# A change to a kernel

A Trainium2 kernel in raw Bass. Each change is traced through the code before it is run; then its result is given, and at the end why.

## The inputs

From the reference program:

~~~python
D_MODEL = 1024
BATCH = 1
SEQ = 256
DEPTH = 1
DEC_BATCH = 8
DEC_SEQ = 8
PAST_LEN = 2048
PAGE_SIZE = 128
GLA_HEADS = 4
GLA_DK = D_MODEL // 8
GLA_DV = D_MODEL // 4
GLA_KEY = GLA_HEADS * GLA_DK
GLA_VAL = GLA_HEADS * GLA_DV
GATE_RANK = 16
GATE_NORMALIZER = 16.0
GLA_CHUNK = 64
RMS_EPS = 1e-6
POOL_GROUPS = 4
POOL_WIDTH = D_MODEL // 2
POOL_GC = POOL_WIDTH // POOL_GROUPS
POOL_WINDOWS = (2, 4, 8, 16)
POOL_WMAX = 16
POOL_BUF = POOL_WMAX - 1
N_EXPERTS = 32
TOP_K = 4
D_FF = D_MODEL
SWIGLU_LIMIT = 7.0
GLU_ALPHA = 1.702
MOE_BLOCK = 128
LN_EPS = 1e-5
DEEPNORM_ALPHA = (2.0 * DEPTH) ** 0.25
DEEPNORM_BETA = (8.0 * DEPTH) ** -0.25
IN_SIZES = (GLA_KEY, GLA_KEY, GLA_VAL, GATE_RANK, GLA_VAL, POOL_WIDTH, D_MODEL, D_MODEL)
N_IN = sum(IN_SIZES)
kernel_name = 'gla_pool_gated_moe_deepnorm_step'
~~~

The reference program's inputs, by name, type and shape:

~~~text
x_prompt: float32 [1, 256, 1024]
x_sample: float32 [8, 8, 1024]
state_gla: float32 [1, 8, 4, 128, 256]
state_pool: float32 [1, 8, 15, 512]
w_in: float32 [1, 1024, 5648]
w_gk2: float32 [1, 16, 512]
b_gk: float32 [1, 512]
gla_norm_w: float32 [1, 256]
w_branch_gla: float32 [1, 1024, 1024]
w_pool_grp: float32 [1, 4, 128, 128]
pool_scale: float32 [1, 512]
w_branch_pool: float32 [1, 512, 1024]
b_gates: float32 [1, 2048]
w_out: float32 [1, 1024, 1024]
ln1_g: float32 [1, 1024]
ln1_b: float32 [1, 1024]
w_router: float32 [1, 1024, 32]
b_router: float32 [1, 32]
w_gu: float32 [1, 32, 1024, 2048]
b_gu: float32 [1, 32, 2048]
w_down: float32 [1, 32, 1024, 1024]
b_down: float32 [1, 32, 1024]
ln2_g: float32 [1, 1024]
ln2_b: float32 [1, 1024]
~~~

## The kernel

This version passes the check below. Parts that the changes do not touch are left out, as marked.

~~~python
from contextlib import ExitStack
import concourse.bass as bass
from concourse import mybir
D = 1024
KC = D // 128
NP, B, L = 256, 8, 8
NS = B * L
NT = NP + NS
HEADS, DK, DV = 4, 128, 256
C = 64
PBUF = 15
WMAX = 16
# ... lines 13 to 28 left out
MIX_UNITS = ([("k", i) for i in range(2)] + [("q", i) for i in range(2)] + [("v", i) for i in range(4)]
             + [(kind, i) for i in range(4) for kind in ("g", "ga")]
             + [("u", i) for i in range(2)] + [("ba", i) for i in range(4)] + [("gb", i) for i in range(4)]
             + [("bb", i) for i in range(2)]
# ... lines 33 to 35 left out
NMIX = len(MIX_UNITS)
UP_UNITS, DOWN_UNITS = KC, KC // 2
EXP_UNITS = UP_UNITS + DOWN_UNITS
COL0 = {"q": 0, "k": 512, "v": 1024, "lr": 2048, "g": 2064, "u": 3088, "ga": 3600, "gb": 4624}
PRODUCTS = ([("xt", i) for i in range(KC)] + [("k", i) for i in range(4)] + [("lr",), ("cols",)] + [("q", 0)]
            + [("gk", i) for i in range(4)] + [("q", i) for i in range(1, 4)] + [("bgt",)]
# ... lines 42 to 52 stand in the diff
            + [("rk",), ("cnt",), ("gwt",)])
NO = {p: n for n, p in enumerate(PRODUCTS)}
LAST_USE = [len(range(i, len(PRODUCTS), 8)) for i in range(8)]
def unit_at(n):
    if n < UP_UNITS:
        return True, 0, n
# ... lines 59 to 65 left out
NCST = 0
for _name, _n in (("ident", 128), ("ones", 128), ("pmask", 128), ("smask", 64), ("upto", 128),
                  ("iota64", 64), ("iota32", 32), ("bmask", B), ("rcnt", 64)):
    CST[_name] = (NCST, _n)
    NCST += _n
def constants():
    import numpy as np
    c = np.zeros((128, NCST), np.float32)
# ... lines 74 to 78 left out
    put("ident", p[:, None] == i)
    put("ones", 1.0)
    put("pmask", (p[:, None] // C == i // C) & (p[:, None] <= i))
    j = np.arange(64)
    put("smask", (p[:, None] // L == j // L) & (p[:, None] <= j))
# ... lines 84 to 86 left out
    put("bmask", p[:, None] // L == np.arange(B))
# ... lines 88 to 90 left out
    starts[:, :, 0:NP:C] = 0.0
    starts[:, :, NP:NT:L] = 0.0
# ... lines 93 to 96 left out
XT = 0
QR = 2560
KR = 3840
# ... lines 100 to 102 left out
BB = 7680
# ... lines 104 to 106 left out
KLT = 13312
OT = 14848
WRT = GA2 + 640
SP = 17408
SS = 19456
G = 21504
SO = 24064
RMS = SO + 2048
CONST = 26624
BGU = CONST + NCST
# ... lines 117 to 120 left out
ARENA = MISC + 64
# ... lines 122 to 145 left out
def build(nc, x_p, x_s, state_gla, state_pool, w_in, w_gk2, b_gk, gla_norm_w, w_bgla, w_grp, pool_scale,
          w_bpool, b_gates, w_out, ln1_g, ln1_b, w_router, b_router, w_gu, b_gu, w_down, b_down, ln2_g, ln2_b,
          c_cols, c_starts, c_lists, y_p, y_s, ngp, npp, ngs, nps):
# ... lines 149 to 154 left out
    with ExitStack() as ctx:
        def sem(name):
            return ctx.enter_context(nc.semaphore(name))
        f32r = mybir.dt.float32r
        with nc.sbuf_tensor("arena_r", [128, ARENA], f32r) as ar_r, \
                nc.sbuf_tensor("ring_r", [128, MORE_AT, UNIT], f32r) as ring_r:
            pass
        ar = ctx.enter_context(nc.sbuf_tensor("arena", [128, ARENA], f32))
# ... lines 163 to 166 left out
        ps = [ctx.enter_context(nc.psum_tensor(f"bank{i}", [128, 512], f32)) for i in range(8)]
        def reg(at, n, *dims, p=128, p0=0):
            v = ar[p0:p0 + p, at:at + n]
            if len(dims) == 1:
                v = v.rearrange("p (a b) -> p a b", a=dims[0])
            if len(dims) == 2:
                v = v.rearrange("p (a b c) -> p a b c", a=dims[0], b=dims[1])
            return v
        def cst(name, p=128, n=None):
            at, full = CST[name]
            return ar[0:p, CONST + at:CONST + at + (n or full)]
        ident = cst("ident")
        def reg_r(at, n, dim):
            return ar_r[:, at:at + n].rearrange("p (a b) -> p a b", a=dim)
        xt = (reg_r(XT, KC * NT, KC),
# ... lines 182 to 188 stand in the diff
        ke = reg(KE, HEADS * NT, HEADS)
        bb = reg(BB, HEADS * NT, HEADS)
        ee = reg(EE, HEADS * NT, HEADS)
        xr = reg(VR, 3 * D, 3)
        v = xr
        klt = reg(KLT, 3 * 512, 3)
# ... lines 195 to 201 left out
        sp_st = reg(SP, 2 * 4 * DV, 2, 4)
        ss_st = [reg(SS, B * DV, B), reg(SO, B * DV, B)]
        gs = reg(G, 8 * NT, 8)
        ga = [reg(QE + (2 + i) * NT, NT) if i < 6 else reg(GA2 + (i - 6) * NT, NT) for i in range(8)]
        gb = reg(OT, 8 * NT, 8)
        klm = reg(KR, B * DK, B, p=NS)
        po = reg(KR, 4 * NT, 4)
        up_pad = reg(BB, 4 * (PBUF + NP), 4)
        us_pad = reg(KLT, 4 * B * (PBUF + L), 4, B)
        spb = reg(SP, 512, p=B * PBUF)
        wgrp = reg(SP + 512, 512, 4)
        wrt = reg(WRT, 256, KC)
        pool_out_p = ar[0:PBUF, SP + 1024:SP + 1536]
        pool_out_s = ar[0:NS, SS:SS + 512]
        ln1 = (reg(KR, D), reg(BB, D))
        ln2 = (reg(LN2, D), reg(LN2 + D, D))
        wlr = reg(KE, KC * 16, KC)
        wgk2 = ar[0:16, KE + 128:KE + 640]
        lrt = ar[0:16, KE + 640:KE + 960]
        rows = ar[0:26, KE + 960:KE + 1088]
        bgu_rows = ar[0:NE, G:G + 2048]
        bdn_rows = ar[0:NE, BDR:BDR + D]
        gwt = ar[0:NE, GWT:GWT + NT]
        bgu = reg(BGU, 512, 16)
# ... lines 226 to 230 left out
        xgt = reg(XGT, 1024, KC)
        onehot = reg(OH, 3 * 128, 3)
        onehot_w = reg(OHW, 3 * 128, 3)
        actt = reg(ACTT, 512, KC)
        g1 = reg(G1, 512, KC)
        u1 = reg(U1, 512, KC)
        sg = reg(SG, 512, KC)
# ... lines 238 to 247 left out
        lists = ar[0:1, LISTS:LISTS + 2 * NID]
        found = ar[0:1, LISTS + 2 * NID:LISTS + 4 * NID]
# ... lines 250 to 256 left out
        sm = reg(MISC + 30, 3 * TOPK, 3)
        rsum = reg(MISC + 42, 3)
        top24 = ar[0:1, LISTS + 4 * NID:LISTS + 4 * NID + RANKS]
        low = ar[0:1, LISTS + 4 * NID + RANKS:LISTS + 4 * NID + 2 * RANKS]
        filled = [sem(f"slot{i}_filled") for i in range(SLOTS)]
# ... lines 262 to 267 stand in the diff
        starts_in = sem("starts_in")
        ss_in = [sem(f"ss_in{i}") for i in range(HEADS)]
        x_again = sem("x_again")
        late_in = sem("late_in")
        ln1_in = sem("ln1_in")
# ... lines 273 to 278 left out
        xt_ready = sem("xt_ready")
# ... lines 280 to 294 left out
        v_ready = sem("v_ready")
        sig_ready = sem("sig_ready")
        g_ready = sem("g_ready")
        at_ready = sem("at_ready")
        klt_ready = sem("klt_ready")
# ... lines 300 to 307 left out
        u_ready = sem("u_ready")
        pb_ready = sem("pb_ready")
        po_ready = sem("po_ready")
        pg_ready = sem("pg_ready")
        pool_out_ready = sem("pool_out_ready")
        gb_ready = sem("gb_ready")
# ... lines 314 to 347 left out
        def full(name):
            n = NO[name]
            return bank_full[n % 8], n // 8 + 1
        def freed(name):
            return bank_free[NO[name] % 8]
        def bank(name):
            return ps[NO[name] % 8]
# ... lines 355 to 360 left out
        for kind, i in MIX_UNITS:
# ... lines 362 to 365 left out
            elif kind == "bb":
# ... lines 367 to 370 left out
        for n, (kind, i) in enumerate(MIX_UNITS[:NSPLIT - 2]):
            for half in range(2):
                if kind == "v":
                    p = ("v", i, 2)
                elif MIX_UNITS[n + 2][0] == "bb":
# ... lines 376 to 379 left out
        def parts(n):
            chunks = 4 if MIX_UNITS[n][0] == "bb" else KC
# ... lines 382 to 388 left out
        FREE_AFTER = ([None] * MORE + [("gb", 7)] * 2 + [LAST[u] for u in MIX_UNITS[-8:-4]] + [LAST[("bb", 1)]] * 2
# ... lines 390 to 403 left out
        def by_chunk(view, t):
            if t == 0:
                return view[:, :, 0:NP].rearrange("p h (c i) -> p h c i", i=C)
            return view[:, :, NP:NT].rearrange("p h (c i) -> p h c i", i=L)
        block = ctx.enter_context(nc.Block())
        @block.sync
        def _(sp):
# ... lines 411 to 419 stand in the diff
                    at = 0
                    for vec, count in ((b_gates, 16), (b_gk, 4), (gla_norm_w, 2), (pool_scale, 4)):
                        sp.dma_start(rows[at:at + count, :], vec[0, :].rearrange("(c p) -> c p", p=128)).then_inc(small_in, 16)
                        at += count
                if n >= RING:
                    sp.wait_ge(*full(LAST[MIX_UNITS[n - RING]]))
                dst = ring[:, n % RING, :]
                if kind in COL0:
                    src = w_in[0, :, COL0[kind] + 256 * i:COL0[kind] + 256 * (i + 1)]
                    sp.dma_start(dst.rearrange("p (c n) -> p c n", c=KC),
                                 src.rearrange("(c p) n -> p c n", p=128)).then_inc(filled[n % RING], 16)
                elif kind == "bb":
                    src = w_bpool[0, :, 512 * i:512 * (i + 1)]
                    sp.dma_start(dst.rearrange("p (c n) -> p c n", c=4),
                                 src.rearrange("(c p) n -> p c n", p=128)).then_inc(filled[n % RING], 16)
                else:
                    w = w_bgla if kind == "ba" else w_out
                    src = w[0, :, 256 * i:256 * (i + 1)]
                    sp.dma_start(dst.rearrange("p (c n) -> p c n", c=KC),
                                 src.rearrange("(c p) n -> p c n", p=128)).then_inc(filled[n % RING], 16)
            def load_unit(is_up, e, j, pos):
                s = POSITIONS[pos]
                dst = slot_view(pos)
                if is_up:
                    src = w_gu[0, ds(e, 1), j * 128:(j + 1) * 128, :].rearrange("e p n -> p (e n)")
                    sp.dma_start(dst, src).then_inc(filled[s], 16)
                else:
                    src = w_down[0, ds(e, 1), j * 256:(j + 1) * 256, :].rearrange("e (c p) n -> p (e c) n", p=128)
                    sp.dma_start(dst.rearrange("p (c n) -> p c n", c=2), src).then_inc(filled[s], 16)
            def next_unit(n, m=None):
# ... lines 450 to 453 left out
                sp.wait_ge(up_used if was_up else down_used, count)
                is_up, e, j = unit_at(n)
                load_unit(is_up, e if m is None else m * PERIOD + e, j, n % SLOTS)
            sp.wait_ge(stored_s, 16 * HEADS)
            sp.wait_ge(stored_p, 16 * HEADS)
            sp.wait_ge(po_ready, 5)
            sp.wait_ge(stored, 16 * 2)
            sp.wait_ge(late_in, 16 * (3 + B))
            for n in range(SLOTS):
                if n >= MORE:
                    sp.wait_ge(*full(FREE_AFTER[n]))
# ... lines 465 to 468 left out
            with sp.Fori(0, (NE - 3) // PERIOD) as loop:
                m = sp.snap(loop)
# ... lines 471 to 474 left out
            sp.wait_ge(lists_ready, 1)
            count = sp.value_load(n_later[0:1, 0:1], min_val=0, max_val=RANKS)
            with sp.If(count > 0):
                with sp.Fori(0, count) as b:
                    e = sp.value_load(later[0:1, 1, ds(b, 1)], min_val=0, max_val=NE - 1)
                    sp.wait_ge(down_used, b * DOWN_UNITS + NE * DOWN_UNITS)
                    for j in range(EXP_UNITS):
                        load_unit(j < UP_UNITS, e, j if j < UP_UNITS else j - UP_UNITS, j)
            for t, (t0, n) in enumerate(TILES):
                sp.wait_ge(y_final, 2 * t + 2)
                dst = y_p[0, t0:t0 + n, :] if t < 2 else y_s.rearrange("b s d -> (b s) d")
                sp.dma_start(dst, y[0:n, t, :]).then_inc(y_stored, 16)
            sp.wait_ge(y_stored, 16 * 3)
            sp.wait_ge(stored_s, 16 * 4)
# ... lines 489 to 494 stand in the diff
            def load_states(h):
                pool.dma_start(ss_st[h % 2], state_gla[0, :, h, :, :].rearrange("b d v -> d b v"))\
                    .then_inc(ss_in[h], 16)
            load_states(0)
            load_states(1)
# ... lines 500 to 512 left out
            pool.dma_start(nps[0, :, 0:PBUF - L, :], state_pool[0, :, L:PBUF, :]).then_inc(stored, 16)
            pool.wait_ge(pool_out_ready, 2)
            pool.dma_start(npp[0, 0, :, :], pool_out_p).then_inc(stored, 16)
            for b in range(B):
                pool.dma_start(nps[0, b, PBUF - L:PBUF, :], pool_out_s[b * L:(b + 1) * L, :]).then_inc(late_in, 16)
            pool.wait_ge(late_in, 16 * (3 + B))
            pool.wait_ge(*full(("ba", 7)))
            for t, (t0, n) in enumerate(TILES):
                src = x_p[0, t0:t0 + n, :] if t < 2 else x_s.rearrange("b s d -> (b s) d")
                pool.dma_start(xr[0:n, t, :], src).then_inc(x_again, 16)
# ... lines 523 to 528 stand in the diff
            pool.dma_start(ln2[0], ln2_g[0:1, :].broadcast_to([128, D])).then_inc(ln2_in, 16)
            pool.dma_start(ln2[1], ln2_b[0:1, :].broadcast_to([128, D])).then_inc(ln2_in, 16)
            pool.wait_ge(stored, 16 * 2)
        @block.tensor
        def _(pe):
            mm = nc.tensor.matmul
            def claim(name):
                n = NO[name]
                if n >= 8:
                    pe.wait_ge(bank_free[n % 8], n // 8)
                return ps[n % 8]
# ... lines 540 to 542 left out
            def weights_times(kind, i, rhs, chunks=KC, per_unit=2, between=None):
                n = UNIT_NO[(kind, i // per_unit)]
                w = parts(n)[1:]
                split(n, (i % per_unit) * 2 // per_unit)
                o = claim((kind, i))
                f0 = (i % per_unit) * 128
                for c in range(chunks):
                    if between is not None:
                        between(c)
                    for a, b in THREE:
# ... lines 553 to 569 stand in the diff
                for a, b in THREE:
                    last = mm(o[:, 0:NT], wlr_parts[a][:, c, :], xt[b][:, c, :],
                              start=c == 0 and a + b == 0, stop=c == KC - 1 and a == 1)
            last.then_inc(full(("lr",))[0], 1)
            o = claim(("cols",))
            nc.tensor.transpose(o[:, 0:26], rows, ident[0:26, 0:26]).then_inc(full(("cols",))[0], 1)
            weights_times("q", 0, xt)
            pe.wait_ge(lr_ready, 1)
            for i in range(4):
                o = claim(("gk", i))
                mm(o[:, 0:NT], wgk2[:, i * 128:(i + 1) * 128], lrt, start=True, stop=True)\
                    .then_inc(full(("gk", i))[0], 1)
            for i in range(1, 4):
                weights_times("q", i, xt)
            pe.wait_ge(bgu_in, 16)
            o = claim(("bgt",))
            for c in range(16):
                last = nc.tensor.transpose(o[:, c * NE:(c + 1) * NE], bgu_rows[:, c * 128:(c + 1) * 128],
                                           ident[0:NE, 0:NE])
            last.then_inc(full(("bgt",))[0], 1)
            def tokens_times(kind, j, t, acts):
                w = unit(kind, j).rearrange("p (c n) -> p c n", c=KC)
                t0 = TILES[t][0]
                o = claim((kind, j, t))
                for c in range(KC):
                    last = mm(o[:, 0:256], acts[c][:, t0:t0 + 128], w[:, c, :], start=c == 0, stop=c == KC - 1)
                last.then_inc(full((kind, j, t))[0], 1)
            def samples_times(kind, s, acts, counted=None):
                name = (kind + "s", s)
                o = claim(name)
                for c in range(KC):
                    if counted is not None:
                        pe.wait_ge(counted, c + 1)
                    for side in range(2):
                        w = unit(kind, 2 * s + side).rearrange("p (c n) -> p c n", c=KC)
                        last = mm(o[side * NS:(side + 1) * NS, 0:256], acts[c][:, NP:NT], w[:, c, :],
                                  start=c == 0, stop=c == KC - 1)
                last.then_inc(full(name)[0], 1)
            for j in range(4):
# ... lines 609 to 611 left out
                for t in range(3):
                    t0 = (0, 128, NT - 128)[t]
                    o = claim(("v", j, t))
                    for c in range(KC):
                        for a, b in THREE:
                            last = mm(o[:, 0:256], xt[a][:, c, t0:t0 + 128], w[b][:, c, :],
                                      start=c == 0 and a + b == 0, stop=c == KC - 1 and a == 1)
                    last.then_inc(full(("v", j, t))[0], 1)
            pe.wait_ge(qk_ready, 4)
            for t, (t0, n) in enumerate(TILES):
                o = claim(("a", t))
                for h in range(HEADS):
                    last = mm(o[0:n, h * n:(h + 1) * n], ke[:, h, t0:t0 + n], qe[:, h, t0:t0 + n], start=True, stop=True)
                last.then_inc(full(("a", t))[0], 1)
            for t, (t0, n) in enumerate(TILES):
                o = claim(("kt", t))
# ... lines 628 to 644 stand in the diff
                    def one(b):
                        s0 = NP + b * L
                        mm(outs[vc][:, s0:s0 + L], ss_st[h % 2][:, b, vc * 128:(vc + 1) * 128],
# ... lines 648 to 654 stand in the diff
                    f0 = h * DV + vc * 128
                    for t, (t0, n) in enumerate(TILES):
                        mm(o[:, t0:t0 + n], v[0:n, t, f0:f0 + 128], at_[0:n, t, h * n:(h + 1) * n],
                           start=False, stop=False, skip_group_check=True)
                    for c in range(1, NP // C):
                        last = mm(o[:, c * C:(c + 1) * C], sp_st[:, h % 2, c - 1, vc * 128:(vc + 1) * 128],
                                  q[:, h, c * C:(c + 1) * C], start=False, stop=c == NP // C - 1,
# ... lines 662 to 664 left out
                for i in range(4):
                    o = claim(("kvs", h, i))
                    for half in range(2):
                        last = mm(o[:, half * DV:(half + 1) * DV], klm[:, 2 * i + half, :],
                                  v[0:NS, 2, h * DV:(h + 1) * DV], start=True, stop=True)
                    last.then_inc(full(("kvs", h, i))[0], 1)
                weights_times("ga", 2 * h, xt)
                weights_times("ga", 2 * h + 1, xt)
                pe.wait_ge(sq_ready, 2 * h + 2)
                o = claim(("rms", h))
                for vc in range(2):
                    last = mm(o[:, 0:NT], cst("ones"), sq[:, vc, :], start=vc == 0, stop=vc == 1)
                last.then_inc(full(("rms", h))[0], 1)
            for i in range(4):
                weights_times("u", i, xt)
            pe.wait_ge(o_split, 2)
            for i in range(8):
                weights_times("ba", i, o_parts)
            pe.wait_ge(late_in, 48)
            o = claim(("pb",))
            for g in range(4):
                last = nc.tensor.transpose(o[:, g * 120:(g + 1) * 120], spb[:, g * 128:(g + 1) * 128],
                                           ident[0:120, 0:120])
            last.then_inc(full(("pb",))[0], 1)
            pe.wait_ge(u_ready, 4)
            o = claim(("up",))
            for g in range(4):
                last = nc.tensor.transpose(o[0:PBUF, g * 128:(g + 1) * 128], up_pad[:, g, NP:NP + PBUF], ident)
            last.then_inc(full(("up",))[0], 1)
            pe.wait_ge(po_ready, 1)
            o = claim(("us",))
# ... lines 696 to 707 stand in the diff
            def turn_h(t, h_count, ht_count):
                t0, n = TILES[t]
                for half in range(2):
                    pe.wait_ge(h_ready, h_count + half)
                    o = claim(("ht", t, half))
                    for c in range(4):
                        f0 = (4 * half + c) * 128
                        last = nc.tensor.transpose(o[:, c * n:(c + 1) * n], hrow[0:n, t, f0:f0 + 128], ident[0:n, 0:n])
                    last.then_inc(full(("ht", t, half))[0], 1)
                o = claim(("lg", t))
                pe.wait_ge(ht_ready, ht_count)
                for c in range(KC):
                    last = mm(o[0:n, 0:NE], ot[:, c, t0:t0 + n], wrt[:, c, :], start=c == 0, stop=c == KC - 1)
# ... lines 721 to 733 left out
            o = claim(("rk",))
            for t, (t0, n) in enumerate(TILES):
                for s in range(t):
                    mm(o[:, t * NE:(t + 1) * NE], cst("ones"), msk[:, s, :], start=s == 0, stop=False)
                last = mm(o[:, t * NE:(t + 1) * NE], cst("upto", p=n), msk[0:n, t, :], start=t == 0, stop=True)
            last.then_inc(full(("rk",))[0], 1)
            o = claim(("cnt",))
            for t, (t0, n) in enumerate(TILES):
                last = mm(o[0:1, 0:NE], cst("ones", p=n, n=1), msk[0:n, t, :], start=t == 0, stop=t == 2)
            last.then_inc(full(("cnt",))[0], 1)
            def gather(pair_count):
                pe.wait_ge(onehot_ready, pair_count)
                for c in range(KC):
                    for t, (t0, n) in enumerate(TILES):
                        last = mm(ps[6 + c // 4][:, (c % 4) * 128:(c % 4 + 1) * 128], hrow[0:n, t, c * 128:(c + 1) * 128],
                                  onehot[0:n, t, :], start=t == 0, stop=t == 2)
                last.then_inc(gathered, 1)
            def turn_slots(pair_count):
                pe.wait_ge(onehot_w_ready, pair_count)
                for t, (t0, n) in enumerate(TILES):
                    last = nc.tensor.transpose(ps[5][:, t0:t0 + n], onehot_w[0:n, t, :], ident[0:n, 0:n])
# ... lines 755 to 862 left out
        def _(act):
# ... lines 864 to 877 left out
            for c in range(KC):
                act.wait_ge(*full(("xt", c)))
                A(xt[0][:, c, :], bank(("xt", c))[:, 0:NT], ACT.Copy).then_inc(xt_high, 1)
# ... lines 881 to 884 left out
            A(wlr_parts[0].rearrange("p c (r n) -> p c r n", n=16), wlr.unsqueeze(2).broadcast_to([128, KC, 8, 16]), ACT.Copy)                .then_inc(wlr_high, 1)
            high_part(1, 0)
            high_part(1, 1)
            for i in range(4):
                act.wait_ge(*full(("k", i)))
                A(k[:, i, :], bank(("k", i))[:, 0:NT], ACT.Copy).then_inc(freed(("k", i)), 1)
                high_after(("k", i))
            act.wait_ge(*full(("lr",)))
            A(lrt, bank(("lr",))[0:16, 0:NT], ACT.Copy).then_inc(lr_ready, 1)
            act.wait_ge(lr_ready, 1)
            act.sem_inc(freed(("lr",)), 1)
# ... lines 896 to 900 left out
            act.sem_inc(qk_in, 1)
# ... lines 902 to 904 left out
            act.wait_ge(xt_ready, KC)
# ... lines 906 to 913 left out
            A(qe[:, :, :], bb[:, :, :], ACT.Exp, scale=1.0 / 16).then_inc(exp_ready, 1)
            A(ke[:, :, :], bb[:, :, :], ACT.Exp, scale=-1.0 / 16).then_inc(exp_ready, 1)
# ... lines 916 to 919 left out
            for t, (t0, n) in enumerate(TILES):
                act.wait_ge(*full(("kt", t)))
                A(klt[0:n, t, :], bank(("kt", t))[0:n, :], ACT.Copy).then_inc(klt_ready, 1)
            act.wait_ge(klt_ready, 3)
            for t in range(3):
                act.sem_inc(freed(("kt", t)), 1)
            for name in PRODUCTS[NO[("v", 0, 0)]:NO[("v", 3, 2)] + 1]:
                act.wait_ge(freed(name), NO[name] // 8 + 1)
            act.sem_inc(v_ready, 1)
            for h in range(HEADS):
                for i in (2 * h, 2 * h + 1):
                    act.wait_ge(*full(("g", i)))
                    A(gs[:, i, :], bank(("g", i))[:, 0:NT], ACT.Sigmoid).then_inc(sig_ready, 1)
# ... lines 933 to 935 left out
                for vc in range(2):
                    act.wait_ge(*full(("o", h, vc)))
                    A(sq[:, vc, :], bank(("o", h, vc))[:, 0:NT], ACT.Square).then_inc(sq_ready, 1)
                    A(ot[:, 2 * h + vc, :], bank(("o", h, vc))[:, 0:NT], ACT.Copy).then_inc(freed(("o", h, vc)), 1)
                for i in (2 * h, 2 * h + 1):
                    act.wait_ge(*full(("ga", i)))
                    A(ga[i], bank(("ga", i))[:, 0:NT], ACT.Sigmoid, bias=cols[:, i:i + 1])\
# ... lines 943 to 947 left out
                A(rms, bank(("rms", h))[:, 0:NT], ACT.Sqrt, bias=eps_rms, scale=1.0 / DV)\
                    .then_inc(freed(("rms", h)), 1)
            act.wait_ge(freed(("ga", 7)), NO[("ga", 7)] // 8 + 1)
            act.sem_inc(ga_ready, 1)
# ... lines 952 to 955 left out
            for i in range(4):
                act.wait_ge(*full(("u", i)))
                A(up_pad[:, i, PBUF:], bank(("u", i))[:, 0:NP], ACT.Copy)
                A(us_pad[:, i, :, PBUF:], bank(("u", i))[:, NP:NT].rearrange("p (b s) -> p b s", s=L), ACT.Copy)\
                    .then_inc(u_ready, 1)
                high_after(("u", i))
            act.wait_ge(u_ready, 4)
            for i in range(4):
                act.sem_inc(freed(("u", i)), 1)
            for i in range(8):
                high_after(("ba", i))
            for name, dst, n in ((("up",), pool_out_p, PBUF), (("us",), pool_out_s, NS)):
                act.wait_ge(*full(name))
                A(dst, bank(name)[0:n, :], ACT.Copy).then_inc(pool_out_ready, 1)
# ... lines 970 to 985 stand in the diff
                    act.wait_ge(*full(("ht", t, half)))
                    A(ot[:, 4 * half:4 * half + 4, t0:t0 + n],
                      bank(("ht", t, half))[:, 0:4 * n].rearrange("p (c n) -> p c n", n=n), ACT.Copy)\
                        .then_inc(ht_ready, 1)
            for i, t in enumerate(ORDER):
# ... lines 991 to 995 left out
                for half in range(2):
                    act.sem_inc(freed(("ht", t, half)), 1)
# ... lines 998 to 1052 left out
        def _(dve):
# ... lines 1054 to 1064 left out
            def low_after(p):
                for n, half in AFTER.get(p, ()):
                    low_part(n, half)
            V.memset(eps_rms, RMS_EPS)
            V.memset(eps_ln, LN_EPS)
            for c in range(KC):
                dve.wait_ge(*full(("xt", c)))
                dve.wait_ge(xt_high, c + 1)
                V.tensor_tensor(xt[1][:, c, :], bank(("xt", c))[:, 0:NT], xt[0][:, c, :], ALU.subtract)\
                    .then_inc(xt_ready, 1)
# ... lines 1075 to 1078 left out
            V.tensor_tensor(wlr_parts[1].rearrange("p c (r n) -> p c r n", n=16),
                            wlr.unsqueeze(2).broadcast_to([128, KC, 8, 16]),
                            wlr_parts[0].rearrange("p c (r n) -> p c r n", n=16), ALU.subtract).then_inc(wlr_ready, 1)
            dve.wait_ge(xt_ready, KC)
            for c in range(KC):
                dve.sem_inc(freed(("xt", c)), 1)
            low_part(1, 0)
            low_part(1, 1)
            for i in range(4):
                low_after(("k", i))
            dve.wait_ge(*full(("cols",)))
            V.tensor_copy(cols, bank(("cols",))[:, 0:26]).then_inc(freed(("cols",)), 1)
            dve.wait_ge(freed(("cols",)), NO[("cols",)] // 8 + 1)
            low_after(("q", 0))
            for i in range(4):
                dve.wait_ge(*full(("gk", i)))
                V.tensor_scalar(bb[:, i, :], bank(("gk", i))[:, 0:NT], cols[:, 16 + i:17 + i], None, ALU.add)\
                    .then_inc(freed(("gk", i)), 1)
            for i in range(4):
                dve.wait_ge(freed(("gk", i)), NO[("gk", i)] // 8 + 1)
            V.scalar_tensor_tensor(ee[:, :, :], bb[:, :, :], -1.0, bb[:, :, :], ALU.mult, ALU.max).then_inc(z_ready, 1)
            for i in range(1, 4):
                low_after(("q", i))
            dve.wait_ge(soft_ready, 1)
            link(V.scalar_tensor_tensor(bb[:, :, :], bb[:, :, :], 0.0, ee[:, :, :], ALU.min, ALU.subtract))
            dve.wait_ge(starts_in, 32)
            link(V.tensor_tensor_scan(reg(EE, HEADS * NT), starts, reg(BB, HEADS * NT), 0.0, ALU.mult, ALU.add))
            for t, n in ((0, C), (1, L)):
                cum, dif, rest = by_chunk(ee, t), by_chunk(bb, t), by_chunk(bl, t)
                shape = list(cum.shape)
# ... lines 1109 to 1128 stand in the diff
                for h in range(HEADS):
                    last = V.copy_predicated(at_[0:n, t, h * n:(h + 1) * n], m, bank(("a", t))[0:n, h * n:(h + 1) * n])
                last.then_inc(at_ready, 1)
            dve.wait_ge(at_ready, 3)
            for t in range(3):
# ... lines 1134 to 1145 stand in the diff
                    name = ("kv", h, c % 2)
                    src = bank(name)[:, (c // 2) * DV:(c // 2 + 1) * DV]
                    dve.wait_ge(*full(name))
                    if c == 0:
                        V.tensor_copy(sp_st[:, h % 2, 0, :], src).then_inc(sp_ready, 1)
                    else:
                        dve.wait_ge(sp_ready, 4 * h + c)
                        V.scalar_tensor_tensor(sp_st[:, h % 2, c, :], sp_st[:, h % 2, c - 1, :], dec[:, h, c:c + 1],
                                               src, ALU.mult, ALU.add).then_inc(sp_ready, 1)
# ... lines 1155 to 1166 stand in the diff
                    ins = V.scalar_tensor_tensor(ss_st[h % 2][:, b, :], ss_st[h % 2][:, b, :], dec[:, h, 4 + b:5 + b],
                                                 bank(name)[:, (b % 2) * DV:(b % 2 + 1) * DV], ALU.mult, ALU.add)
                    if b % 2:
                        ins.then_inc(freed(name), 1)
                for i in range(4):
                    name = ("kvs", h, i)
                    dve.wait_ge(freed(name), NO[name] // 8 + 1)
                dve.sem_inc(ss_ready, 1)
                for i in (2 * h, 2 * h + 1):
                    low_after(("ga", i))
                dve.wait_ge(freed(("rms", h)), NO[("rms", h)] // 8 + 1)
                link(V.reciprocal(rms, rms))
                for vc in range(2):
                    dve.wait_ge(freed(("o", h, vc)), NO[("o", h, vc)] // 8 + 1)
                    i = 2 * h + vc
                    dve.wait_ge(freed(("g", i)), NO[("g", i)] // 8 + 1)
                    last = V.scalar_tensor_tensor(ot[:, i, :], ot[:, i, :], cols[:, 20 + vc:21 + vc], rms,
                                                  ALU.mult, ALU.mult)
                link(last)
                V.tensor_tensor(ot[:, 2 * h:2 * h + 2, :], ot[:, 2 * h:2 * h + 2, :], gs[:, 2 * h:2 * h + 2, :],
                                ALU.mult).then_inc(ot_ready, 1)
            V.memset(up_pad[:, :, 0:PBUF], 0.0).then_inc(pads_zero, 1)
            for half in range(2):
                dve.wait_ge(o_high, half + 1)
                V.tensor_tensor(o_parts[1][:, 4 * half:4 * half + 4, :], ot[:, 4 * half:4 * half + 4, :],
# ... lines 1192 to 1197 stand in the diff
                V.tensor_tensor(ga[i], ga[i], bank(("ba", i))[:, 0:NT], ALU.mult)\
                    .then_inc(freed(("ba", i)), 1)
                low_after(("ba", i))
            dve.wait_ge(*full(("pb",)))
            V.tensor_copy(us_pad[:, :, :, 0:PBUF].rearrange("p g b r -> p (g b) r"),
# ... lines 1203 to 1211 stand in the diff
                ws = reg(at + PBUF + NP, B * (PBUF + L), B)
                win.append((reg(at, PBUF + NP), ws))
            for g in range(4):
                cp, cs = up_pad[:, g, :], us_pad[:, g, :, :]
                lo = 0
                for s in range(g + 1):
# ... lines 1218 to 1220 left out
                    V.tensor_tensor(np_[:, lo:], cp[:, lo:], cp[:, lo - step:PBUF + NP - step], ALU.add)
                    link(V.tensor_tensor(ns_[:, :, lo:], cs[:, :, lo:], cs[:, :, lo - step:PBUF + L - step], ALU.add))
                    cp, cs = np_, ns_
                w = 2.0 ** -(g + 1)
                at = CST["rcnt"][0] + CONST + 16 * g
                link(V.tensor_tensor(win[(g + 1) % 2][0][:, 0:16], cp[:, PBUF:PBUF + 16], ar[:, at:at + 16], ALU.mult))
                V.tensor_tensor(po[:, g, 0:16], win[(g + 1) % 2][0][:, 0:16], up_pad[:, g, PBUF:PBUF + 16], ALU.subtract)
                V.scalar_tensor_tensor(po[:, g, 16:NP], cp[:, PBUF + 16:], w, up_pad[:, g, PBUF + 16:], ALU.mult,
                                       ALU.subtract)
                V.scalar_tensor_tensor(po[:, g, NP:NT].rearrange("p (b s) -> p b s", s=L), cs[:, :, PBUF:], w,
# ... lines 1231 to 1237 stand in the diff
                dve.wait_ge(pg_high, g + 1)
                V.scalar_tensor_tensor(pg[1][:, g, :], bank(("grp", g))[:, 0:NT], cols[:, 22 + g:23 + g], pg[0][:, g, :],
                                       ALU.mult, ALU.subtract).then_inc(pg_ready, 1)
# ... lines 1241 to 1246 stand in the diff
                ins = V.tensor_tensor(gb[:, i, :], gb[:, i, :], bank(("bb", i))[:, 0:NT], ALU.mult)
                ins.then_inc(freed(("bb", i)), 1)
                dve.wait_ge(freed(("bb", i)), NO[("bb", i)] // 8 + 1)
                V.tensor_tensor(ga[i], ga[i], gb[:, i, :], ALU.add).then_inc(merged, 1)
            dve.wait_ge(x_again, 48)
            normed = [0]
# ... lines 1253 to 1255 left out
            def layer_norm(src, dst, n, count, done, gain, bias):
# ... lines 1257 to 1259 left out
                link(V.scalar_tensor_tensor(dst, src, mv[0:n, 0:1], gain[0:n], ALU.subtract, ALU.mult))
                dve.wait_ge(std_ready, count)
                link(V.reciprocal(rstd[0:n], rstd[0:n]))
                for half in range(2):
                    d = dst[:, half * 512:(half + 1) * 512]
                    V.scalar_tensor_tensor(d, d, rstd[0:n], bias[0:n, half * 512:(half + 1) * 512],
                                           ALU.mult, ALU.add).then_inc(done, 1)
            def route(i, t):
                n = TILES[t][1]
                dve.wait_ge(*full(("lg", t)))
                link(V.tensor_tensor(lg[0:n, t, :], bank(("lg", t))[0:n, 0:NE], brt[0:n], ALU.add))
                link(V.max(mx[0:n], lg[0:n, t, :]))
                V.max_index(top_idx[0:n, :], mx[0:n], lg[0:n, t, :]).then_inc(freed(("lg", t)), 1)
                dve.wait_ge(freed(("lg", t)), NO[("lg", t)] // 8 + 1)
# ... lines 1274 to 1283 left out
            for s in range(2):
                dve.wait_ge(*full(("outs", s)))
                for side in range(2):
                    j = 2 * s + side
                    part = xr[0:NS, 2, j * 256:(j + 1) * 256]
                    last = V.scalar_tensor_tensor(part, part, ALPHA, bank(("outs", s))[side * NS:(side + 1) * NS, 0:256],
                                                  ALU.mult, ALU.add)
                last.then_inc(freed(("outs", s)), 1)
                dve.wait_ge(freed(("outs", s)), NO[("outs", s)] // 8 + 1)
                stats(xr[0:NS, 2, :], NS, s)
            layer_norm(xr[0:NS, 2, :], hrow[0:NS, 2, :], NS, 1, h_ready, *ln1)
            for t in range(2):
                for j in range(4):
# ... lines 1297 to 1300 left out
                    dve.wait_ge(freed(("out", j, t)), NO[("out", j, t)] // 8 + 1)
# ... lines 1302 to 1311 left out
            V.tensor_tensor(rank[:, :, 0:NE], bank(("rk",))[:, 0:3 * NE].rearrange("p (t e) -> p t e", t=3), msk,
                            ALU.mult).then_inc(freed(("rk",)), 1)
            dve.wait_ge(freed(("rk",)), NO[("rk",)] // 8 + 1)
# ... lines 1315 to 1327 left out
            def gated(idx, e, base):
# ... lines 1329 to 1340 left out
                V.scalar_tensor_tensor(u1[:, :, :], u1[:, :, :], 1.0, g1[:, :, :], ALU.add, ALU.mult).then_inc(blk, 1)
                dve.wait_ge(blk, base + 4)
                dve.wait_ge(swish_ready, idx + 1)
                V.tensor_tensor(actt[:, :, :], u1[:, :, :], sg[:, :, :], ALU.mult).then_inc(act_ready, 1)
# ... lines 1345 to 1390 left out
            dve.sem_inc(soft4_done, 1)
# ... lines 1392 to 1408 left out
            dve.sem_inc(freed(("cnt",)), 1)
            dve.wait_ge(*full(("gwt",)))
            V.tensor_copy(gwt, bank(("gwt",))[0:NE, 0:NT]).then_inc(gwt_ready, 1)
            dve.wait_ge(gwt_ready, 1)
            dve.sem_inc(freed(("gwt",)), 1)
            keep_up(0)
            for t, (t0, n) in enumerate(TILES):
                for i in range(2):
                    dve.wait_ge(yb_full, 2 * t + i + 1)
                    V.scalar_tensor_tensor(y[0:n, t, i * 512:(i + 1) * 512], hrow[0:n, t, i * 512:(i + 1) * 512], ALPHA,
                                           ps[2 + 2 * t + i][0:n, :], ALU.mult, ALU.add).then_inc(yb_used, 1)
# ... lines 1420 to 1467 left out
~~~

## The check

Each version is built for the chip and then run in the instruction-level simulator with its race detector on. The run must end, and the outputs must be finite and agree with the reference within bounds. A version can fail by a data race, a semaphore race, a deadlock, NaN or inf, wrong values, a read of memory that it has not written, or a refusal by the build. The simulator fills memory that was never written with NaN and refuses most reads of bytes that still belong to an earlier tile. The race detector takes semaphore waits and drains, with what follows from them, as order. Queue order serves between TensorE's matmuls and transposes, except in the row-tile case below; on another engine it does not order a compute instruction's write after an earlier compute instruction's read, whatever the distance. It also counts as data races, when nothing orders them, two engines on one PSUM bank and 32-partition quadrant, reads included; two matmuls from different row tiles of one tiling mode into one bank and quadrant; and two Pool instructions in which different Q7 cores both read or both write the same 16 partitions, the cores being counted from each operand's start partition. A wait on an engine's compute instruction covers its earlier compute instructions. Most reads of SBUF or PSUM bytes last written under another tensor's name are refused, padding included.

## Change 1, to the kernel above

~~~diff
--- before.py
+++ after.py
@@ -42,11 +42,11 @@
             + [("v", j, t) for j in range(4) for t in range(3)]
             + [("a", t) for t in range(3)] + [("kt", t) for t in range(3)]
             + [x for h in range(HEADS) for x in
-               [("kv", h, 0), ("kv", h, 1), ("o", h, 0), ("o", h, 1), ("g", 2 * h), ("g", 2 * h + 1)]
+               [("o", h, 0), ("o", h, 1), ("g", 2 * h), ("kv", h, 0), ("kv", h, 1), ("g", 2 * h + 1)]
                + [("kvs", h, i) for i in range(4)] + [("ga", 2 * h), ("ga", 2 * h + 1), ("rms", h)]]
             + [("u", i) for i in range(4)] + [("ba", i) for i in range(8)]
-            + [("pb",), ("up",), ("us",)] + [("gb", i) for i in range(8)] + [("grp", i) for i in range(4)]
-            + [("bb", i) for i in range(8)]
+            + [("pb",), ("up",), ("us",)] + [("gb", i) for i in range(6)] + [("grp", i) for i in range(4)]
+            + [("gb", i) for i in range(6, 8)] + [("bb", i) for i in range(8)]
             + [("outs", 0), ("outs", 1)] + [("out", j, 0) for j in range(4)]
             + [("ht", 2, 0), ("ht", 2, 1), ("lg", 2)] + [("out", j, 1) for j in range(4)]
             + [x for t in range(2) for x in [("ht", t, 0), ("ht", t, 1), ("lg", t)]]
@@ -182,7 +182,7 @@
               ring_r[:, XLOW:XLOW + 2, :].rearrange("p s n -> p (s n)")[:, 0:KC * NT].rearrange("p (a b) -> p a b", a=KC))
         wlr_parts = (reg_r(WLR, KC * 128, KC), reg_r(WLR + KC * 128, KC * 128, KC))
         o_parts = (reg_r(VR, 8 * NT, 8), reg_r(OT, 8 * NT, 8))
-        pg = (reg_r(QR, 4 * NT, 4), reg_r(XT, 4 * NT, 4))
+        pg = (reg_r(QR, 4 * NT, 4), reg_r(KLT, 4 * NT, 4))
         q = reg(QR, HEADS * NT, HEADS)
         k = reg(KR, HEADS * NT, HEADS)
         qe = reg(QE, HEADS * NT, HEADS)
@@ -262,6 +262,7 @@
         bank_full = [sem(f"bank{i}_full") for i in range(8)]
         bank_free = [sem(f"bank{i}_free") for i in range(8)]
         x_in = sem("x_in")
+        ident_in = sem("ident_in")
         cst_in = sem("cst_in")
         small_in = sem("small_in")
         bgu_in = sem("bgu_in")
@@ -411,9 +412,10 @@
             for t, (t0, n) in enumerate(TILES):
                 src = x_p[0, t0:t0 + n, :] if t < 2 else x_s.rearrange("b s d -> (b s) d")
                 sp.dma_start(xr[0:n, t, :], src).then_inc(x_in, 16)
-            sp.dma_start(ar[:, CONST:CONST + NCST], c_cols).then_inc(cst_in, 16)
+            sp.dma_start(ident, c_cols[:, 0:128]).then_inc(ident_in, 16)
             for n, (kind, i) in enumerate(MIX_UNITS):
                 if n == 1:
+                    sp.dma_start(ar[:, CONST + 128:CONST + NCST], c_cols[:, 128:]).then_inc(cst_in, 16)
                     sp.dma_start(wlr, w_in[0, :, COL0["lr"]:COL0["lr"] + 16].rearrange("(c p) n -> p c n", p=128))\
                         .then_inc(small_in, 16)
                     sp.dma_start(wgk2, w_gk2[0, :, :]).then_inc(small_in, 16)
@@ -489,6 +491,7 @@
             sp.wait_ge(stored_p, 16 * 4)
         @block.gpsimd
         def _(pool):
+            pool.wait_ge(x_in, 48)
             pool.dma_start(bgu_rows, b_gu[0, :, :]).then_inc(bgu_in, 16)
             pool.dma_start(starts, c_starts).then_inc(starts_in, 16)
             pool.dma_start(brt, b_router[0:1, :].broadcast_to([128, NE])).then_inc(starts_in, 16)
@@ -523,6 +526,7 @@
             pool.wait_ge(*full(("grp", 3)))
             pool.dma_start(ln1[0], ln1_g[0:1, :].broadcast_to([128, D])).then_inc(ln1_in, 16)
             pool.dma_start(ln1[1], ln1_b[0:1, :].broadcast_to([128, D])).then_inc(ln1_in, 16)
+            pool.wait_ge(*full(("bb", 7)))
             pool.dma_start(lists, c_lists).then_inc(late_in, 16)
             pool.wait_ge(*full(("lg", 1)))
             pool.dma_start(bdn_rows, b_down[0, :, :]).then_inc(bgu_in, 16)
@@ -553,17 +557,18 @@
                         last = mm(o[:, 0:NT], w[a][:, c, f0:f0 + 128], rhs[b][:, c, :],
                                   start=c == 0 and a + b == 0, stop=c == chunks - 1 and a == 1)
                 last.then_inc(full((kind, i))[0], 1)
-            pe.wait_ge(cst_in, 16)
+            pe.wait_ge(ident_in, 16)
             pe.wait_ge(x_in, 48)
             for c in range(KC):
                 o = claim(("xt", c))
                 for t, (t0, n) in enumerate(TILES):
                     last = nc.tensor.transpose(o[:, t0:t0 + n], xr[0:n, t, c * 128:(c + 1) * 128], ident[0:n, 0:n])
                 last.then_inc(full(("xt", c))[0], 1)
-            pe.wait_ge(xt_ready, KC)
-            for i in range(4):
+            weights_times("k", 0, xt, between=lambda c: pe.wait_ge(xt_ready, c + 1))
+            for i in range(1, 4):
                 weights_times("k", i, xt)
             pe.wait_ge(small_in, 16 * 6)
+            pe.wait_ge(cst_in, 16)
             pe.wait_ge(wlr_ready, 1)
             o = claim(("lr",))
             for c in range(KC):
@@ -628,17 +633,7 @@
                 for h in range(HEADS):
                     last = nc.tensor.transpose(o[0:n, h * 128:(h + 1) * 128], k[:, h, t0:t0 + n], ident)
                 last.then_inc(full(("kt", t))[0], 1)
-            pe.wait_ge(klt_ready, 3)
-            pe.wait_ge(v_ready, 1)
-            pe.wait_ge(at_ready, 3)
             for h in range(HEADS):
-                for half in range(2):
-                    o = claim(("kv", h, half))
-                    for c2 in range(2):
-                        p0 = half * C
-                        last = mm(o[:, c2 * DV:(c2 + 1) * DV], klt[p0:p0 + C, c2, h * 128:(h + 1) * 128],
-                                  v[p0:p0 + C, c2, h * DV:(h + 1) * DV], start=True, stop=True)
-                    last.then_inc(full(("kv", h, half))[0], 1)
                 outs = [claim(("o", h, vc)) for vc in range(2)]
                 pe.wait_ge(ss_in[h], 16)
                 def old_states(vc):
@@ -648,7 +643,19 @@
                            q[:, h, s0:s0 + L], start=b == 0, stop=False, skip_group_check=True)
                     return one
                 weights_times("g", 2 * h, xt, between=old_states(0))
+                if h == 0:
+                    pe.wait_ge(klt_ready, 3)
+                    pe.wait_ge(v_ready, 1)
+                for half in range(2):
+                    o = claim(("kv", h, half))
+                    for c2 in range(2):
+                        p0 = half * C
+                        last = mm(o[:, c2 * DV:(c2 + 1) * DV], klt[p0:p0 + C, c2, h * 128:(h + 1) * 128],
+                                  v[p0:p0 + C, c2, h * DV:(h + 1) * DV], start=True, stop=True)
+                    last.then_inc(full(("kv", h, half))[0], 1)
                 weights_times("g", 2 * h + 1, xt, between=old_states(1))
+                if h == 0:
+                    pe.wait_ge(at_ready, 3)
                 pe.wait_ge(sp_ready, 4 * (h + 1))
                 for vc in range(2):
                     o = outs[vc]
@@ -696,12 +703,14 @@
             for g in range(4):
                 last = nc.tensor.transpose(o[0:NS, g * 128:(g + 1) * 128], po[:, g, NP:NT], ident)
             last.then_inc(full(("us",))[0], 1)
-            for i in range(8):
+            for i in range(6):
                 weights_times("gb", i, xt)
             for g in range(4):
                 pe.wait_ge(po_ready, g + 2)
                 o = claim(("grp", g))
                 mm(o[:, 0:NT], wgrp[:, g, :], po[:, g, :], start=True, stop=True).then_inc(full(("grp", g))[0], 1)
+            for i in range(6, 8):
+                weights_times("gb", i, xt)
             pe.wait_ge(pg_ready, 4)
             for i in range(8):
                 weights_times("bb", i, pg, chunks=4, per_unit=4)
@@ -970,16 +979,21 @@
             act.wait_ge(pool_out_ready, 2)
             for name in (("up",), ("us",)):
                 act.sem_inc(freed(name), 1)
-            for i in range(8):
+            def keep_gb(i):
                 act.wait_ge(*full(("gb", i)))
                 A(gb[:, i, :], bank(("gb", i))[:, 0:NT], ACT.Sigmoid, bias=cols[:, 8 + i:9 + i])\
                     .then_inc(freed(("gb", i)), 1)
                 high_after(("gb", i))
-            act.sem_inc(gb_ready, 1)
+            for i in range(6):
+                keep_gb(i)
             for g in range(4):
                 act.wait_ge(*full(("grp", g)))
                 A(pg[0][:, g, :], bank(("grp", g))[:, 0:NT], ACT.Copy, scale=cols[:, 22 + g:23 + g])\
                     .then_inc(pg_high, 1)
+            for i in range(6, 8):
+                keep_gb(i)
+            act.wait_ge(freed(("gb", 7)), NO[("gb", 7)] // 8 + 1)
+            act.sem_inc(gb_ready, 1)
             def turned_h(t):
                 t0, n = TILES[t]
                 for half in range(2):
@@ -1109,20 +1123,20 @@
                 V.tensor_tensor(dif, cum, cum[:, :, :, n // 2:n // 2 + 1].broadcast_to(shape), ALU.subtract)
                 last = V.tensor_tensor(rest, cum[:, :, :, n - 1:n].broadcast_to(shape), cum, ALU.subtract)
             last.then_inc(diff_ready, 1)
+            dve.wait_ge(*full(("bgt",)))
+            V.tensor_copy(reg(BGU, 512), bank(("bgt",))[:, :]).then_inc(freed(("bgt",)), 1)
             low_after(("v", 0, 2))
             dve.wait_ge(exp_ready, 4)
             dve.wait_ge(qk_in, 1)
             V.tensor_tensor(qe[:, :, :], qe[:, :, :], q[:, :, :], ALU.mult).then_inc(qk_ready, 1)
             V.tensor_tensor(ke[:, :, :], ke[:, :, :], k[:, :, :], ALU.mult).then_inc(qk_ready, 1)
+            low_after(("v", 1, 2))
             V.tensor_tensor(q[:, :, :], q[:, :, :], eb[:, :, :], ALU.mult).then_inc(qk_ready, 1)
             V.tensor_tensor(k[:, :, :], k[:, :, :], bl[:, :, :], ALU.mult).then_inc(qk_ready, 1)
             V.tensor_copy(dec[:, :, 0:4].rearrange("p h (c a) -> p h c a", a=1), by_chunk(eb, 0)[:, :, :, C - 1:C])
             link(V.tensor_copy(dec[:, :, 4:12].rearrange("p h (c a) -> p h c a", a=1), by_chunk(eb, 1)[:, :, :, L - 1:L]))
             link(V.memset(reg(BB, 1536), 0.0))
-            dve.wait_ge(*full(("bgt",)))
-            V.tensor_copy(reg(BGU, 512), bank(("bgt",))[:, :]).then_inc(freed(("bgt",)), 1)
-            for j in range(1, 4):
-                low_after(("v", j, 2))
+            low_after(("v", 2, 2))
             for t, (t0, n) in enumerate(TILES):
                 dve.wait_ge(*full(("a", t)))
                 m = cst("pmask" if t < 2 else "smask", p=n).bitcast(i32)
@@ -1134,12 +1148,21 @@
                 dve.sem_inc(freed(("a", t)), 1)
             dve.wait_ge(klt_ready, 3)
             dve.wait_ge(*full(("kt", 2)))
+            def silu(i):
+                dve.wait_ge(*full(("g", i)))
+                dve.wait_ge(sig_ready, i + 1)
+                V.tensor_tensor(gs[:, i, :], gs[:, i, :], bank(("g", i))[:, 0:NT], ALU.mult)\
+                    .then_inc(freed(("g", i)), 1)
+                low_after(("g", i))
             for h in range(HEADS):
                 if h:
                     dve.wait_ge(*full(("kvs", h - 1, 3)))
                 V.tensor_tensor(klm, klt[0:NS, 2, h * 128:(h + 1) * 128].unsqueeze(1).broadcast_to([NS, B, DK]),
                                 cst("bmask", p=NS).unsqueeze(2).broadcast_to([NS, B, DK]), ALU.mult)\
                     .then_inc(klm_ready, 1)
+                if h == 0:
+                    low_after(("v", 3, 2))
+                silu(2 * h)
                 if h >= 2:
                     dve.wait_ge(stored_p, 16 * (h - 1))
                 for c in range(4):
@@ -1155,12 +1178,7 @@
                 dve.wait_ge(sp_ready, 4 * h + 4)
                 dve.sem_inc(freed(("kv", h, 0)), 1)
                 dve.sem_inc(freed(("kv", h, 1)), 1)
-                for i in (2 * h, 2 * h + 1):
-                    dve.wait_ge(*full(("g", i)))
-                    dve.wait_ge(sig_ready, i + 1)
-                    V.tensor_tensor(gs[:, i, :], gs[:, i, :], bank(("g", i))[:, 0:NT], ALU.mult)\
-                        .then_inc(freed(("g", i)), 1)
-                    low_after(("g", i))
+                silu(2 * h + 1)
                 dve.wait_ge(*full(("kvs", h, 3)))
                 for b in range(B):
                     name = ("kvs", h, b // 2)
@@ -1192,6 +1210,10 @@
                                 o_parts[0][:, 4 * half:4 * half + 4, :], ALU.subtract).then_inc(o_split, 1)
             for i in range(4):
                 low_after(("u", i))
+            dve.wait_ge(u_ready, 4)
+            for g in range(4):
+                last = V.tensor_copy(po[:, g, NP:NT].rearrange("p (b s) -> p b s", s=L), us_pad[:, g, :, PBUF:])
+            last.then_inc(po_ready, 1)
             dve.wait_ge(ga_ready, 1)
             for i in range(8):
                 dve.wait_ge(*full(("ba", i)))
@@ -1203,9 +1225,6 @@
                           bank(("pb",))[:, 0:480].rearrange("p (g r) -> p g r", r=PBUF)).then_inc(freed(("pb",)), 1)
             dve.wait_ge(u_ready, 4)
             dve.wait_ge(freed(("pb",)), NO[("pb",)] // 8 + 1)
-            for g in range(4):
-                last = V.tensor_copy(po[:, g, NP:NT].rearrange("p (b s) -> p b s", s=L), us_pad[:, g, :, PBUF:])
-            last.then_inc(po_ready, 1)
             dve.wait_ge(*full(("us",)))
             win = []
             for at in (SS + 512, SS + 512 + (PBUF + NP) + B * (PBUF + L)):
@@ -1231,7 +1250,7 @@
                                        us_pad[:, g, :, PBUF:], ALU.mult, ALU.subtract).then_inc(po_ready, 1)
                 dve.wait_ge(po_ready, g + 2)
                 low_after(("gb", g))
-            for i in range(4, 8):
+            for i in range(4, 6):
                 low_after(("gb", i))
             for g in range(4):
                 dve.wait_ge(*full(("grp", g)))
@@ -1241,6 +1260,8 @@
             dve.wait_ge(pg_ready, 4)
             for g in range(4):
                 dve.sem_inc(freed(("grp", g)), 1)
+            for i in range(6, 8):
+                low_after(("gb", i))
             dve.wait_ge(gb_ready, 1)
             for i in range(8):
                 dve.wait_ge(*full(("bb", i)))
~~~

### Trace

1. Hunks in order.
- PRODUCTS: per head o0, o1, g(2h), kv0, kv1, g(2h+1); gb0-5, grp0-3, gb6-7, bb. Banks (`NO % 8`) move.
- `pg[1]` moves from XT to KLT, 1280 columns 13312..14592 under `arena_r`.
- New `ident_in`; the constants load splits, the rest on `cst_in` at n == 1.
- Pool waits `x_in` 48 first; waits full(bb,7) before `lists`.
- PE: waits `ident_in`; k0 waits `xt_ready` per chunk; `cst_in` before lr; kv moves between g(2h) and g(2h+1); `klt_ready`, `v_ready`, `at_ready` waits move; gb6-7 follow grp.
- ACT: `keep_gb`, grp copies between gb5 and gb6; `gb_ready` after freed(gb,7).
- DVE: bgt copy earlier; `low_after` v calls spread out; `silu` split; `po` sample copy earlier; low_after gb6-7 later.

2. Product numbers. xt 0-7, k 8-11, lr 12, cols 13, q0 14, gk 15-18, q1-3 19-21, bgt 22, v 23-34, a 35-37, kt 38-40. Head h starts at 41+13h (13 products). u 93-96, ba 97-104, pb 105, up 106, us 107, gb0-5 108-113, grp 114-117, gb6-7 118-119, bb 120-127. Each claim of n needs n-8 freed.

3. k0 with `between`. `claim(("k",0))` is n=8 and waits `bank_free[0] >= 1`. DVE gives it only after `dve.wait_ge(xt_ready, KC)`. The claim stands before the chunk loop, so k0 still starts after all 8 chunks. xt_ready depends on the xt transposes and ACT's `xt_high`, all issued earlier. No cycle.

4. Constants. PE reads `ident` after `ident_in` 16, one DMA on that semaphore. `pe.wait_ge(cst_in, 16)` precedes lr, so every product from n=12 follows it. DVE's pmask, bmask and rcnt reads follow full(a,t), full(kt,2) and later products. `cst("ones")` on PE is first used at rms. Closed by the new `cst_in` wait. Waits in omitted ACT and DVE lines are not shown.

5. Head 0 banks: o0 41/b1, o1 42/b2, g0 43/b3, kv0 44/b4, kv1 45/b5, g1 46/b6, kvs 47-50 (b7,0,1,2), ga 51-52, rms 53.
- claim o0, o1 need v(3,1)=33 and v(3,2)=34 freed; the evacuation is in omitted lines 906-919.
- g0 needs a0 freed, kv0 a1, kv1 a2. DVE frees these after `at_ready` 3, ahead of its head loop. So PE already holds at_ready by the g0 claim.
- g1 needs kt0, freed by ACT after `klt_ready` 3.
- kvs0..3 need kt1, kt2, o0, o1; ACT frees o after full(o), issued before kvs.

6. Head 1 (54): o0 needs g1 (46), o1 needs kvs0 (47), g2 needs kvs1, kv0 57 needs kvs2, kv1 58 needs kvs3, g3 59 needs ga0, kvs 60-63 need ga1, rms0, o(1,0), o(1,1). DVE frees kvs(0,*) after full(kvs,0,3), depending on nothing of head 1. Within head 0, ga0 51 needs g0 (`silu(0)`), ga1 52 needs kv0, rms 53 needs kv1, all freed before DVE waits on kvs3. Head 3 (80) has the same offsets; u0 93 needs g7 (85). No cycle.

7. Order inside a head. DVE: klm, `silu(2h)` (full g, `sig_ready` 2h+1), kv states, `sp_ready` 4h+4, `silu(2h+1)`. PE: g(2h), kv, g(2h+1), wait `sp_ready`. Can g(2h+1) wait on DVE work held behind kv? g(2h) and g(2h+1) are halves 0 and 1 of one unit, and its split parts come from earlier products by `AFTER`, keyed two units back. kv is issued before g(2h+1) and needs no split. Closed.

8. Postponed `low_after(("v",3,2))`. By the loop over `MIX_UNITS[n + 2]`, v3 is unit 7 and feeds unit 9, which is ("ga",0): units run g0=8, ga0=9. g0's unit is fed by `low_after(("v",2,2))`, issued before the a loop, so PE's g0 product is not starved. ga(0) is needed after kvs, when DVE has passed klm(0). v2 (unit 6) is fed by low_after(v,0,2), v3 by low_after(v,1,2). The latter follows `exp_ready` 4, as before. The call order is unchanged, so a running split count keeps its meaning. `split` and `low_part` are left out.

9. Interleaved accumulation. o(h,0) opens with `start=b == 0` in its own bank; kv writes banks two and three further on. The Trainium skill, "PSUM — Partial Sum Buffer", states that a first matmul clears bits only in the bank holding its output. The two kv halves come from row tiles 0 and 64 but sit in different banks (4, 5). kv0 reuses a1's bank only after the claim wait. g0 precedes `v_ready` but beside its split weights reads only xt, `ss_st` and q; q was covered by `qk_ready` 4.

10. Earlier `po` sample copy. It writes KR+g*320+256.., overlapping `klm` (KR..KR+1024), read by kvs(3,*). DVE waited full(kvs,3,3), and DVE's klm write precedes klm_ready, which PE took. `u_ready` 4 covers ACT's writes of `us_pad`. `po_ready` still counts 1 then 2..5. Later rewrites of `po[:, g, NP:NT]` follow `dve.wait_ge(*full(("us",)))`.

11. `pg[1]` over `us_pad` (KLT..KLT+736). Readers of `us_pad` are DVE's copy (po_ready 1) and the window loop; `dve.wait_ge(po_ready, g + 2)` up to 5 covers them before the first write of `pg[1]`. `klt` readers on PE ended before grp. 14592 is below OT 14848. PE reads it as `arena_r`, the name it was written under, after `pg_ready` 4. The move is needed because gb6-7 now read `xt[0]` at XT after grp. `pg[0]` at QR does not touch xt.

12. What else lies in 13312..14592? `WRT = GA2 + 640`, and GA2, WLR and LISTS are in omitted lines. The new pool wait full(bb,7) before `lists` orders that DMA after PE's last read of `pg`. If `late_in` counts 3+B before it, SP's wait is unchanged; the pool itself waits 16*(3+B) before issuing `lists`, so that value is unambiguous.

13. Tail banks. gb0-5 need ba3..ba7 and pb; grp0 114 needs up, grp1 us, grp2 gb0, grp3 gb1; gb6 118 needs gb2, gb7 gb3; bb0-1 need gb4-5; bb2-5 need grp0-3 (DVE, after pg_ready 4); bb6-7 need gb6-7. Splits: gb units are 4, then bb 2. The gb6-7 unit is fed by gb2-3, bb unit 0 by gb4-5, bb unit 1 by gb6-7 under the two-back rule. DVE runs low_after(gb,6..7) after freeing grp and before waiting on bb0; PE issues gb6-7 before `pg_ready`. ACT's `keep_gb(6)` follows the grp copies, matching PE's order. grp banks are read by ACT then DVE, ordered by `pg_high`.

14. `gb_ready` now follows freed(gb,7): n=119, value 15 on bank 7, reached by ACT's own increment; bb7 (127) cannot be freed before `gb_ready`. Sound. The bgt copy waits full(bgt), n=22, issued before v; v(2,1)=30 claims its bank, now freed earlier. `FREE_AFTER` on ("gb",7) still names the last xt reader.

15. No deadlock, unordered access or count mismatch follows from the printed lines. The riskiest new access is DVE's write of `pg[1]` over `us_pad`, closed by `dve.wait_ge(po_ready, g + 2)`, with `lists` held by full(bb,7). Residual risk lies in the omitted layout and split tables. The version is expected to pass.

Verdict before the run: it passes the check (chance of passing: 77 in 100).

### Result

The version passed the check.

## Why change 1 passed

A near version failed with a semaphore race:

~~~text
SemaphoreRace: PE (I-795) waits for semaphore $133 cst_in >= 16, which can be met by SP (I-55) (incremented it to 16) and also by SP (I-57) (incremented it to 32): on hardware the wait may pass after either.
~~~

From that version to this one:

~~~diff
--- before.py
+++ after.py
@@ -263,4 +263,5 @@
         bank_free = [sem(f"bank{i}_free") for i in range(8)]
         x_in = sem("x_in")
+        ident_in = sem("ident_in")
         cst_in = sem("cst_in")
         small_in = sem("small_in")
@@ -412,5 +413,5 @@
                 src = x_p[0, t0:t0 + n, :] if t < 2 else x_s.rearrange("b s d -> (b s) d")
                 sp.dma_start(xr[0:n, t, :], src).then_inc(x_in, 16)
-            sp.dma_start(ident, c_cols[:, 0:128]).then_inc(cst_in, 16)
+            sp.dma_start(ident, c_cols[:, 0:128]).then_inc(ident_in, 16)
             for n, (kind, i) in enumerate(MIX_UNITS):
                 if n == 1:
@@ -557,5 +558,5 @@
                                   start=c == 0 and a + b == 0, stop=c == chunks - 1 and a == 1)
                 last.then_inc(full((kind, i))[0], 1)
-            pe.wait_ge(cst_in, 16)
+            pe.wait_ge(ident_in, 16)
             pe.wait_ge(x_in, 48)
             for c in range(KC):
@@ -568,5 +569,5 @@
                 weights_times("k", i, xt)
             pe.wait_ge(small_in, 16 * 6)
-            pe.wait_ge(cst_in, 32)
+            pe.wait_ge(cst_in, 16)
             pe.wait_ge(wlr_ready, 1)
             o = claim(("lr",))
~~~

The change splits the constants load into two DMAs on the SP queue: `ident` first, and `ar[:, CONST + 128:CONST + NCST]` at `n == 1`. SP issues no printed wait between them, so both can be in flight together. The passing version gives each its own semaphore. `pe.wait_ge(ident_in, 16)` before the xt transposes and `pe.wait_ge(cst_in, 16)` before lr can each be met by one DMA only.

The near version put both DMAs on `cst_in` and waited for 16, then for 32. The message names the first wait: PE (I-795) waits for `cst_in >= 16`, which SP (I-55) and SP (I-57) can both meet. These are likely the two constants loads. If the second fills the count, the transposes read `ident` before it has landed.

The rule comes from the message and agrees with the Trainium skill, "DMA: Bandwidth & Descriptors": completion is not in issue order for one issuing engine, and with two DMAs in flight on one semaphore a later DMA's increments can fill an earlier one's count. The wait for 32 needed both DMAs and was sound. In the original kernel `cst_in` carried a single DMA, so 16 was unambiguous. The effect on the chip was not run.

The trace in hindsight. Step 4 decided it: "one DMA on that semaphore" for `ident_in`, with `cst_in` 16 ahead of lr.

Step 9 is false in "kv writes banks two and three further on": by step 5's numbers kv0 and kv1 lie three and four banks past o(h,0), for head 0 banks 4 and 5 against bank 1. The banks still differ, so its conclusion stands.

Steps 5, 7, 8, 12 and 13 rested on left-out lines (v evacuation, `split`, `AFTER`, GA2, LISTS). The pass settles those doubts for the simulator, including `pg[1]` at KLT.

To carry over. When one load is split into two DMAs that can be in flight together and are consumed at different times, check that each wait is met either by a semaphore carrying that DMA alone or by the full count of all DMAs on it whose increments are ordered neither after the wait nor after the increments that the wait counts.
